# A change to a kernel

A Trainium2 kernel in Tile. Each change is traced through the code before it is run; then its result is given, and at the end why.

## The inputs

From the reference program:

~~~python
D_MODEL = 2048
BATCH = 1
SEQ = 512
DEPTH = 1
PLE_DIM = 256
HG_HEADS = 8
HG_DK = 128
HG_DV = 128
HG_WIDTH = HG_HEADS * HG_DK
HG_CHUNK = 64
MLA_HEADS = 8
MLA_NOPE = 128
MLA_ROPE = 64
MLA_V = 128
MLA_Q_LORA = 512
MLA_KV_LORA = 512
MLA_QK = MLA_NOPE + MLA_ROPE
ROPE_THETA = 10000.0
ATTN_BLOCK = 128
PEER_HEADS = 8
PEER_NKEYS = 128
PEER_N = PEER_NKEYS * PEER_NKEYS
PEER_QDIM = 256
PEER_TOPK = 16
PEER_BLOCK = 128
IN_SIZES = (HG_WIDTH, HG_WIDTH, HG_WIDTH, HG_WIDTH,
            MLA_Q_LORA, MLA_KV_LORA, MLA_ROPE, D_MODEL, D_MODEL)
IN_WIDTH = 4 * HG_WIDTH + MLA_Q_LORA + MLA_KV_LORA + MLA_ROPE + 2 * D_MODEL
NORM_EPS = 1e-6
MASK_VALUE = -1e30
kernel_name = "hybrid_hgrn2_mla_peer_block"
_drawn_inputs = setup_inputs
def setup_inputs(seed: int = 0) -> dict:
    key = jax.random.key(seed)
    ks = jax.random.split(key, 24)
    f32 = jnp.float32
    def nrm(k, shape, scale):
        return jax.random.normal(k, shape, f32) * scale
    def gain(k, shape):
        return 1.0 + 0.05 * jax.random.normal(k, shape, f32)
    L, D = DEPTH, D_MODEL
    return {
        "x": nrm(ks[0], (BATCH, SEQ, D), 1.0),
        "p": nrm(ks[1], (DEPTH, BATCH, SEQ, PLE_DIM), 1.0),
        "positions": jnp.broadcast_to(jnp.arange(SEQ, dtype=jnp.int32), (BATCH, SEQ)),
        "norm_mix": gain(ks[2], (L, D)),
        "w_in": nrm(ks[3], (L, D, IN_WIDTH), D ** -0.5),
        "lb_logits": nrm(ks[4], (DEPTH + 1, HG_WIDTH), 0.5),
        "hg_norm": gain(ks[5], (L, HG_WIDTH)),
        "mla_q_norm": gain(ks[6], (L, MLA_Q_LORA)),
        "mla_kv_norm": gain(ks[7], (L, MLA_KV_LORA)),
        "w_uq": nrm(ks[8], (L, MLA_Q_LORA, MLA_HEADS * MLA_QK), MLA_Q_LORA ** -0.5),
        "w_ukv": nrm(ks[9], (L, MLA_KV_LORA, MLA_HEADS * (MLA_NOPE + MLA_V)), MLA_KV_LORA ** -0.5),
        "w_a": nrm(ks[10], (L, HG_WIDTH, D), HG_WIDTH ** -0.5),
        "w_b": nrm(ks[11], (L, MLA_HEADS * MLA_V, D), (MLA_HEADS * MLA_V) ** -0.5),
        "w_o": nrm(ks[12], (L, D, D), D ** -0.5),
        "norm_ffn": gain(ks[13], (L, D)),
        "peer_wq": nrm(ks[14], (L, D, PEER_HEADS * PEER_QDIM), D ** -0.5),
        "peer_k1": nrm(ks[15], (L, PEER_NKEYS, PEER_QDIM // 2), (PEER_QDIM // 2) ** -0.5),
        "peer_k2": nrm(ks[16], (L, PEER_NKEYS, PEER_QDIM // 2), (PEER_QDIM // 2) ** -0.5),
        "peer_u": nrm(ks[17], (L, PEER_N, D), D ** -0.5),
        "peer_v": nrm(ks[18], (L, PEER_N, D), PEER_HEADS ** -0.5),
        "norm_ple": gain(ks[19], (L, D)),
        "w_pg": nrm(ks[20], (L, D, D), D ** -0.5),
        "w_pe": nrm(ks[21], (L, PLE_DIM, D), PLE_DIM ** -0.5),
        "norm_final": gain(ks[22], (D,)),
    }
def setup_inputs(seed=0):
    import zlib
    import numpy as np
    out = dict(_drawn_inputs(seed))
    spreads = {}
    factors = {'mla_q_norm': 5.445,
     'mla_kv_norm': 4.662,
     'norm_ple': 95.568,
     'hg_norm': 6.267,
     'norm_ffn': 3.33}
    for name, (base, spread) in spreads.items():
        noise = np.random.default_rng([zlib.crc32(name.encode()), seed]).standard_normal(out[name].shape)
        drawn = base * np.exp(spread * noise) if base else spread * noise
        out[name] = __import__('jax').numpy.asarray(drawn.astype(out[name].dtype))
    for name, factor in factors.items():
        out[name] = (out[name] * factor).astype(out[name].dtype)
    return out
~~~

## The kernel

This version passes the check below. Parts that the changes do not touch are left out, as marked.

~~~python
import math
from contextlib import ExitStack
import numpy as np
import concourse.bass as bass
import concourse.tile as tile
from concourse import mybir
from concourse._compat import with_exitstack
F32 = mybir.dt.float32
F32R = mybir.dt.float32r
U32 = mybir.dt.uint32
I32 = mybir.dt.int32
AF = mybir.ActivationFunctionType
OP = mybir.AluOpType
AX = mybir.AxisListType
PSUM = bass.MemoryType.PSUM
DRAM = bass.MemoryType.DRAM
T = 512
D = 2048
KT = 16
NA = 128
NB = T - NA
NJ = 8
RAW, SPLIT = 4, 4
TC = 32
EPS = 1e-6
NEG = -1e30
TWO_PI = 2.0 * math.pi
def _pieces(value, count, bits):
    out, rest = [], value
    for _ in range(count - 1):
        m, e = math.frexp(rest)
        p = math.ldexp(math.floor(m * 2 ** bits), e - bits)
        out.append(p)
        rest -= p
    out.append(float(np.float32(rest)))
    return out
@with_exitstack
def kernel_body(ctx: ExitStack, tc: tile.TileContext, a, dbg=None):
    nc = tc.nc
    dbg = dbg or {}
    V, S, G, TE = nc.vector, nc.scalar, nc.gpsimd, nc.tensor
    def flat(t):
        return t.rearrange("p a b -> p (a b)")
    const = ctx.enter_context(tc.tile_pool(name="const", bufs=1, side="left"))
    ws = ctx.enter_context(tc.tile_pool(name="ws", bufs=1, side="left"))
    tmp = ctx.enter_context(tc.tile_pool(name="tmp", bufs=2, side="left"))
    psA = ctx.enter_context(tc.tile_pool(name="psA", bufs=4, space=PSUM))
    psB = ctx.enter_context(tc.tile_pool(name="psB", bufs=4, space=PSUM))
    dram = ctx.enter_context(tc.tile_pool(name="dram", bufs=1, space=DRAM))
    def acc():
        return psA.tile([128, 512], F32, name="acc")
    def mx():
        return psB.tile([128, 512], F32, name="mx")
    def t2(name="t2", bufs=6):
        return tmp.tile([128, 512], F32, name="t2", bufs=bufs)
    class Ring:
        def __init__(self, pool, n, shape, dt, name):
            self.tiles = [pool.tile(shape, dt, name=f"{name}{i}") for i in range(n)]
            self.at = 0
        def __call__(self):
            t = self.tiles[self.at % len(self.tiles)]
            self.at += 1
            return t
# ... lines 64 to 67 left out
        def __init__(self, src, now=True):
            self.raw, self.parts = [], []
            for h in range(2):
                raw = raws()
                nc.sync.dma_start(raw, src[:, h * 1024:(h + 1) * 1024])
                self.raw.append(raw)
            if now:
                self.split()
        def split(self):
            for raw in self.raw:
                hi, lo = his(), los()
                S.activation(hi, raw, AF.Copy)
                V.tensor_tensor(lo, raw, hi.bitcast(F32), op=OP.subtract)
                self.parts.append((hi, lo))
        def part(self, i, n):
            w = 2048 // n
            h, o = divmod(i * w, 1024)
            hi, lo = self.parts[h]
            return hi[:, o:o + w], lo[:, o:o + w]
    class Ahead:
        def __init__(self, srcs):
            self.srcs = list(srcs)
            self.loaded, self.ready = [], []
            self.load()
            self.load()
            self.split()
        def load(self):
            if self.srcs:
                self.loaded.append(Stream(self.srcs.pop(0), now=False))
        def split(self):
            if self.loaded:
                w = self.loaded.pop(0)
                w.split()
                self.ready.append(w)
        def step(self):
            self.load()
            self.split()
            return self.ready.pop(0)
    def mm3(out, lh, ll, rh, rl, start, stop):
        TE.matmul(out, lhsT=lh, rhs=rh, start=start, stop=False)
        TE.matmul(out, lhsT=lh, rhs=rl, start=False, stop=False)
        TE.matmul(out, lhsT=ll, rhs=rh, start=False, stop=stop)
    def split(hi, lo, src, gain=None):
        if gain is None:
            S.activation(hi, src, AF.Copy)
            V.tensor_tensor(lo, src, hi.bitcast(F32), op=OP.subtract)
        else:
            S.activation(hi, src, AF.Copy, scale=gain)
            V.scalar_tensor_tensor(lo, src, gain, hi.bitcast(F32), op0=OP.mult, op1=OP.subtract)
    def cols_proj(src, xh, xl, kt=KT):
        w = Stream(src)
        ps = acc()
        for k in range(kt):
            mm3(ps, *w.part(k, kt), xh[:, k], xl[:, k], k == 0, k == kt - 1)
        return ps
    def rows_proj(srcs, blocks, before=None):
# ... lines 124 to 136 left out
    def rstd_cols(ss, n, name):
        nb = ss.shape[-1]
        rc = tmp.tile([128, 4], F32, name=name, bufs=1)[:, :nb]
        m = tmp.tile([128, 4], F32, name="rc_m", bufs=1)[:, :nb]
        t = tmp.tile([128, 4], F32, name="rc_t", bufs=1)[:, :nb]
# ... lines 142 to 149 left out
    def sums_over_features(sq):
        ps = mx()
        for b in range(4):
            TE.matmul(ps[:, b:b + 1], lhsT=sq[:, b * 128:(b + 1) * 128], rhs=ones[:, :1],
                      start=True, stop=True)
        return ps[:, :4]
    def rows_of(rc, out):
        nb = rc.shape[-1]
        dg = t2()[:, :nb * 128]
        for b in range(nb):
            V.tensor_scalar(dg[:, b * 128:(b + 1) * 128], ident, rc[:, b:b + 1], None, op0=OP.mult)
        ps = mx()[:, :nb * 128]
        TE.matmul(ps, lhsT=ones, rhs=dg, start=True, stop=True)
        S.activation(out, ps, AF.Copy)
        return out
    class SumSq:
        def __init__(self, acc=None):
            self.acc = tmp.tile([128, T], F32, name="sqacc", bufs=1) if acc is None else acc
            self.n = 0
        def add(self, x):
            if self.n == 0:
                S.activation(self.acc, x, AF.Square)
            else:
                s = t2()
                S.activation(s, x, AF.Square)
                V.tensor_tensor(self.acc, self.acc, s, op=OP.add)
            self.n += 1
    def dump(name, src):
        if name in dbg:
            nc.sync.dma_start(dbg[name], src)
    cst = const.tile([128, 770], F32, name="cst")
# ... lines 181 to 183 left out
    tril = const.tile([128, 128], U32, name="tril")
    gains = const.tile([128, 80], F32, name="gains")
# ... lines 186 to 188 left out
    ones = const.tile([128, 128], F32, name="ones")
    V.memset(ones, 1.0)
    eps = const.tile([128, 1], F32, name="eps")
    V.memset(eps, EPS)
    V.tensor_copy(tril, CM[:, 128:256])
    ga_s = [dram.tile([128, T], F32, name=f"ga{i}") for i in range(16)]
    gb_s = [dram.tile([128, T], F32, name=f"gb{i}") for i in range(16)]
    oa_s = [dram.tile([128, T], F32, name=f"oa{i}") for i in range(8)]
    ob_s = [dram.tile([128, T], F32, name=f"ob{i}") for i in range(8)]
    x1_s = [dram.tile([128, T], F32, name=f"x1s{i}") for i in range(16)]
    sc_s = [dram.tile([128, 2048], F32, name=f"sc{i}") for i in range(4)]
    pe_s = [dram.tile([128, T], F32, name=f"pe{i}") for i in range(16)]
    z_s = dram.tile([128 // NJ, 128, NJ, NB], F32, name="z_s")
    G_s = dram.tile([NB // TC, 128, 128 * TC], F32, name="G_s")
    xpool = tc.alloc_tile_pool(name="xpool", bufs=1, side="right")
    xh = xpool.tile([128, KT, T], F32R, name="xh")
    xl = xpool.tile([128, KT, T], F32R, name="xl")
    def x_chunk(k):
        r = t2()
        nc.sync.dma_start(r, a["xT"][k])
        split(xh[:, k], xl[:, k], r, g_mix[:, k:k + 1])
    xblocks = [(xh[:, :, b * 128:(b + 1) * 128], xl[:, :, b * 128:(b + 1) * 128]) for b in range(4)]
    hg = tc.alloc_tile_pool(name="hg", bufs=1, side="left")
    ss = tmp.tile([128, 4], F32, name="ss", bufs=1)
    ss2 = tmp.tile([128, 2, 4], F32, name="ss2", bufs=1)
    def x_stats():
        for b in range(4):
            for h in range(2):
                xr = raws()
                nc.sync.dma_start(xr, a["x"][b * 128:(b + 1) * 128, h * 1024:(h + 1) * 1024])
                S.activation(xr, xr, AF.Square, accum_out=ss2[:, h, b:b + 1])
        V.tensor_tensor(ss, ss2[:, 0], ss2[:, 1], op=OP.add)
        rc = rstd_cols(ss, D, "rc_mix")
        rr = const.tile([128, T], F32, name="rr_mix")
        rows_of(rc, rr)
        return rc, rr
    def lower_bound(cs):
        lbt = hg.tile([128, 2, 512], F32, name="lbt")
# ... lines 227 to 240 left out
    for i in range(2):
        t = hg.tile([128, 4, 128], F32, name=f"abuf{i}")
# ... lines 243 to 245 left out
    for hh in range(2):
# ... lines 247 to 252 left out
        g_t = hg.tile([128, 4, 512], F32, name="g_t")
        k_t = hg.tile([128, 4, 512], F32, name="k_t")
        v_t = hg.tile([128, 4, 512], F32, name="v_t")
        qT = hg.tile([128, 4, T], F32, name="qT")
        ogT = hg.tile([128, 4, T], F32, name="ogT")
# ... lines 258 to 280 left out
        for h in range(4):
# ... lines 282 to 285 left out
            kT = hg.tile([128, T], F32, name="kT", bufs=4)
# ... lines 287 to 294 left out
        for h in range(4):
            head = hh * 4 + h
            hs = slice(h * 128, (h + 1) * 128)
            e1 = hg.tile([128, 4, 128], F32, name="e1", bufs=2)
            e3 = hg.tile([128, 4, 128], F32, name="e3", bufs=1)
            qe = hg.tile([128, T], F32, name="qe", bufs=1)
            e2 = hg.tile([128, 4, 128], F32, name="e2", bufs=2)
# ... lines 302 to 321 left out
            for n in range(7):
                dS = psB.tile([128, 512], F32, name="mx")
# ... lines 324 to 326 left out
                st = hg.tile([128, 128], F32, name="st", bufs=10)
# ... lines 328 to 354 left out
    def gate_proj(src, dst):
        ps = cols_proj(src, xh, xl)
        t = t2()
        V.tensor_tensor(t, ps, rr_mix, op=OP.mult)
        nc.sync.dma_start(dst, t)
    ml = tc.alloc_tile_pool(name="ml", bufs=1, side="left")
    lat = {}
    for name, src, gain in (("q", "w_mq", g_q), ("kv", "w_mkv", g_kv)):
        ch = ml.tile([128, 4, T], F32R, name=f"ch_{name}")
        cl = ml.tile([128, 4, T], F32R, name=f"cl_{name}")
# ... lines 365 to 372 left out
        rr = ml.tile([128, T], F32, name=f"rr_{name}")
        rows_of(rc, rr)
        lat[name] = (ch, cl, rc, rr)
    cosT = ml.tile([128, T], F32, name="cosT")
    sinT = ml.tile([128, T], F32, name="sinT")
    pos_i = tmp.tile([128, T], I32, name="t2", bufs=6)
# ... lines 379 to 394 left out
    krope = ml.tile([128, T], F32, name="krope")
# ... lines 396 to 411 left out
    for hp in range(4):
        w = Stream(a["w_uq"][hp])
        def lat_cols(c, rh, rl):
            ps = acc()
            s = slice(c * 128, c * 128 + 128)
            for k in range(4):
                hi, lo = w.part(k, 4)
                mm3(ps, hi[:, s], lo[:, s], rh[:, k], rl[:, k], k == 0, k == 3)
            return ps
        qn = ml.tile([128, 2, T], F32, name="qn", bufs=2)
        qr = ml.tile([128, T], F32, name="qr", bufs=2)
        kn = ml.tile([128, 2, T], F32, name="kn", bufs=2)
        vv = ml.tile([128, 4, 256], F32, name="vv", bufs=2)
# ... lines 425 to 446 left out
        for c in range(2):
# ... lines 448 to 450 left out
            for qb in range(4):
# ... lines 452 to 457 left out
                st = tmp.tile([128, 4], F32, name="sm", bufs=4)
# ... lines 459 to 483 left out
    opool = tc.alloc_tile_pool(name="opool", bufs=1, side="right")
    ypool = tc.alloc_tile_pool(name="ypool", bufs=1, side="left")
    oh = opool.tile([128, 16, T], F32R, name="oh")
    ol = opool.tile([128, 16, T], F32R, name="ol")
    for i in range(16):
        r = t2()
        nc.sync.dma_start(r, (oa_s + ob_s)[i])
        split(oh[:, i], ol[:, i], r)
    yh = ypool.tile([128, 16, T], F32R, name="yh")
    yl = ypool.tile([128, 16, T], F32R, name="yl")
    for mt in range(0, 16, 2):
        ps = []
        for src, o in (("w_a", 0), ("w_b", 8)):
            w = Stream(a[src][mt // 2])
            for m in range(2):
                p = acc()
                for k in range(8):
                    mm3(p, *w.part(m * 8 + k, 16), oh[:, o + k], ol[:, o + k], k == 0, k == 7)
                ps.append(p)
        for m in range(2):
            ga, gb = t2(), t2()
            nc.sync.dma_start(ga, ga_s[mt + m])
            nc.sync.dma_start(gb, gb_s[mt + m])
            S.activation(ga, ga, AF.Sigmoid)
            S.activation(gb, gb, AF.Sigmoid)
            V.tensor_tensor(ga, ga, ps[m], op=OP.mult)
            V.tensor_tensor(gb, gb, ps[2 + m], op=OP.mult)
            V.tensor_tensor(ga, ga, gb, op=OP.add)
            split(yh[:, mt + m], yl[:, mt + m], ga)
            dump(f"y{mt + m}", ga)
    opool.release()
    x1pool = tc.alloc_tile_pool(name="x1pool", bufs=1, side="right")
    x1 = x1pool.tile([128, 16, T], F32, name="x1")
    sq = SumSq()
    for mt in range(16):
        r = t2()
        nc.sync.dma_start(r, a["xT"][mt])
        ps = cols_proj(a["w_o"][mt], yh, yl)
        V.tensor_tensor(x1[:, mt], ps, r, op=OP.add)
        sq.add(x1[:, mt])
        nc.sync.dma_start(x1_s[mt], x1[:, mt])
        dump(f"x1{mt}", x1[:, mt])
    ph = x1pool.tile([128, 2, T], F32R, name="ph")
    pl = x1pool.tile([128, 2, T], F32R, name="pl")
    for k in range(2):
        r = t2()
        nc.sync.dma_start(r, a["pT"][k])
        split(ph[:, k], pl[:, k], r)
    for m in range(16):
        if m % 8 == 0:
            w = Stream(a["w_pe"][m // 8])
        pe_ps = mx()
        for k in range(2):
            mm3(pe_ps, *w.part((m % 8) * 2 + k, 16), ph[:, k], pl[:, k], k == 0, k == 1)
        t = t2()
        S.activation(t, pe_ps, AF.Copy)
        nc.sync.dma_start(pe_s[m], t)
    ypool.release()
    hpool = tc.alloc_tile_pool(name="hpool", bufs=1, side="left")
    hBh = hpool.tile([128, 16, NB], F32R, name="hBh")
    hBl = hpool.tile([128, 16, NB], F32R, name="hBl")
    hrow = hpool.tile([128, D], F32, name="hrow")
    rc = rstd_cols(sums_over_features(sq.acc), D, "rc_ffn")
    hApool = tc.alloc_tile_pool(name="hApool", bufs=1, side="left")
    hAh = hApool.tile([128, 16, NA], F32R, name="hAh")
    hAl = hApool.tile([128, 16, NA], F32R, name="hAl")
    rr = rows_of(rc, x1pool.tile([128, T], F32, name="rr_ffn"))
    for c in range(4):
        hT_ps = mx()
        for k in range(4):
            kt = c * 4 + k
            t = t2()
            V.scalar_tensor_tensor(t, x1[:, kt], g_ffn[:, kt:kt + 1], rr, op0=OP.mult, op1=OP.mult)
            split(hAh[:, kt], hAl[:, kt], t[:, :NA])
            split(hBh[:, kt], hBl[:, kt], t[:, NA:])
            TE.transpose(hT_ps[:, k * 128:k * 128 + 128], t[:, :NA], ident)
        S.activation(hrow[:, c * 512:(c + 1) * 512], hT_ps, AF.Copy)
    dump("hrow", hrow)
    x1pool.release()
    gpool = tc.alloc_tile_pool(name="gpool", bufs=1, side="right")
    upool = tc.alloc_tile_pool(name="upool", bufs=1, side="right")
    kk_t = upool.tile([128, 2, 128], F32, name="kk_t")
    nc.scalar.dma_start(kk_t, a["kT"].rearrange("h c k -> c h k"))
    hblocks = [(hAh, hAl)] + [(hBh[:, :, b * 128:(b + 1) * 128], hBl[:, :, b * 128:(b + 1) * 128])
                              for b in range(3)]
    def topk16(val, idx, src, width):
        scr = upool.tile([128, 256], F32, name="scr", bufs=2)
        V.max(val[:, 0:8], src)
        V.max_index(idx[:, 0:8], val[:, 0:8], src)
        V.match_replace(scr[:, :width], val[:, 0:8], src, -3.0e38)
        V.max(val[:, 8:16], scr[:, :width])
        V.max_index(idx[:, 8:16], val[:, 8:16], scr[:, :width])
    scores_A = []
    def topk(b, i1o, i2o, gate):
        t = {}
        def start():
            t["scores"] = upool.tile([128, 16, 128], F32, name="scores")
            if b:
                nc.sync.dma_start(flat(t["scores"]), sc_s[b])
            else:
                scores_A.append(t["scores"])
            for n, shape, dt in (("val", [128, 16, 16], F32), ("idx", [128, 16, 16], U32),
                                 ("idf", [128, 16, 16], F32), ("cv", [128, 8, 16], F32),
                                 ("ci", [128, 8, 16], U32), ("cu", [128, 2, 8, 16], U32),
                                 ("cf", [128, 2, 8, 16], F32), ("sm8", [128, 8], F32)):
                t[n] = upool.tile(shape, dt, name=n)
        def halves(i):
            for k in range(i, i + 2):
                topk16(t["val"][:, k], t["idx"][:, k], t["scores"][:, k], 128)
        def cands(h):
            v4 = t["val"].rearrange("p (h s) k -> p h s k", s=2)
            cand = t2().rearrange("p (h x y) -> p h x y", h=2, x=16)
            for c in range(1):
                V.tensor_tensor(cand[:, c], v4[:, h + c, 0, :, None].to_broadcast([128, 16, 16]),
                                v4[:, h + c, 1, None, :].to_broadcast([128, 16, 16]), op=OP.add)
            for c in range(1):
                topk16(t["cv"][:, h + c], t["ci"][:, h + c], flat(cand[:, c]), 256)
        def decode():
            V.tensor_copy(flat(t["idf"]), flat(t["idx"]))
            V.tensor_scalar(t["cu"][:, 0], t["ci"], 4, None, op0=OP.logical_shift_right)
            V.tensor_scalar(t["cu"][:, 1], t["ci"], 15, None, op0=OP.bitwise_and)
            V.tensor_copy(t["cf"], t["cu"])
        def lookup(s, h0, out):
            i4 = t["idf"].rearrange("p (h s) k -> p h s k", s=2)
            for h in range(h0, h0 + 2):
                eq = t2().rearrange("p (x y) -> p x y", y=16)[:, :16]
                V.tensor_tensor(eq, t["cf"][:, s, h, :, None].to_broadcast([128, 16, 16]),
                                iota[:, None, :16].to_broadcast([128, 16, 16]), op=OP.is_equal)
                V.tensor_tensor(eq, eq, i4[:, h, s, None, :].to_broadcast([128, 16, 16]), op=OP.mult)
                V.tensor_reduce(out[:, h * 16:h * 16 + 16], eq, axis=AX.X, op=OP.add)
        def gates():
            cv = t["cv"]
            g3 = gate.rearrange("p (h k) -> p h k", k=16)
            V.tensor_tensor(g3, cv, cv[:, :, 0:1].to_broadcast([128, 8, 16]), op=OP.subtract)
            S.activation(gate, gate, AF.Exp)
            V.tensor_reduce(t["sm8"], g3, axis=AX.X, op=OP.add)
            V.reciprocal(t["sm8"], t["sm8"])
            V.tensor_tensor(g3, g3, t["sm8"][:, :, None].to_broadcast([128, 8, 16]), op=OP.mult)
        steps = [(0, start)]
        steps += [(2.5, lambda i=i: halves(i)) for i in range(0, 16, 2)]
        steps += [(2.5, lambda h=h: cands(h)) for h in range(8)]
        steps += [(1, decode)]
        steps += [(2, lambda s=s, h=h, o=o: lookup(s, h, o)) for s, o in ((0, i1o), (1, i2o)) for h in (0, 2, 4, 6)]
        steps += [(2, gates)]
        return steps
    gateA = gpool.tile([128, 128], F32, name="gateA")
    eA = gpool.tile([128, 128], U32, name="eA")
    zA = gpool.tile([128, 128], F32, name="zA")
    def prep_A():
        i1 = upool.tile([128, 128], F32, name="i1", bufs=2)
        i2 = upool.tile([128, 128], F32, name="i2", bufs=2)
        def experts():
            V.scalar_tensor_tensor(i1, i1, 128.0, i2, op0=OP.mult, op1=OP.add)
            V.tensor_copy(eA, i1)
            gather(a["peer_u"], 0)
            gather(a["peer_u"], 1)
            dump("eA", eA)
            dump("gateA", gateA)
        return topk(0, i1, i2, gateA) + [(1, experts)]
    rows = Ring(gpool, 2, [128, D], F32, "row")
    in_flight = {}
    def gather(tab, s):
        row = rows()
        G.indirect_dma_start(out=row, out_offset=None, in_=tab,
                             in_offset=bass.IndirectOffsetOnAxis(ap=eA[:, s:s + 1], axis=0))
        in_flight[s] = row
    def dot_u(s):
        row = in_flight.pop(s)
        V.scalar_tensor_tensor(row, row, 1.0, hrow, op0=OP.mult, op1=OP.mult,
                               accum_out=zA[:, s:s + 1])
        if s + 2 < 128:
            gather(a["peer_u"], s + 2)
        else:
            gather(a["peer_v"], s + 2 - 128)
    hkT, nhkT = {}, {}
    after_pe, after_pe_next, hold = [], [], [0]
    def prep_B(b):
        i1 = upool.tile([128, 128], F32, name="i1", bufs=2)
        i2 = upool.tile([128, 128], F32, name="i2", bufs=2)
        gt = upool.tile([128, 128], F32, name="gt", bufs=1)
        def turn():
            hkT[b] = upool.tile([128, 3, 128], F32, name="hkT", bufs=2)
            nhkT[b] = upool.tile([128, 128], F32, name="nhkT", bufs=2)
            def pe():
                ps = mx()
                for n, t in enumerate((i1, i2, gt)):
                    TE.transpose(ps[:, n * 128:n * 128 + 128], t, ident)
                def act():
                    S.activation(flat(hkT[b]), ps[:, :384], AF.Copy)
                    S.activation(nhkT[b], ps[:, :128], AF.Copy, scale=-1.0)
                return act
            after_pe.append(lambda: after_pe_next.append(pe))
            hold[0] = 2
        return topk(b + 1, i1, i2, gt) + [(0, turn)]
    stage = [None]
    def gate_tokens(t0):
        if t0 % TC == 0:
            stage[0] = upool.tile([128, 128, TC], F32, name="stage", bufs=1)
        st = stage[0]
        hot = []
        for i in range(4):
            b, t = divmod(t0 + i, 128)
            l = upool.tile([128, 128], F32, name="ohl", bufs=6)
            r = upool.tile([128, 128], F32, name="ohr", bufs=6)
            S.activation(l, iota, AF.Abs, bias=nhkT[b][:, t:t + 1])
            S.activation(l, l, AF.Relu, scale=-1.0, bias=ones[:, :1])
            V.tensor_scalar(r, iota, hkT[b][:, 1, t:t + 1], hkT[b][:, 2, t:t + 1],
                            op0=OP.is_equal, op1=OP.mult)
            hot.append((l, r))
        def pe():
            ps = mx()
            for i, (l, r) in enumerate(hot):
                TE.matmul(ps[:, i * 128:i * 128 + 128], lhsT=l, rhs=r, start=True, stop=True)
            def act():
                o = t0 % TC
                S.activation(st[:, :, o:o + 4], ps.rearrange("p (t j) -> p j t", t=4), AF.Copy)
                if o == TC - 4:
                    nc.scalar.dma_start(G_s[t0 // TC], flat(st))
            return act
        after_pe.append(pe)
    def merge(*lists):
        order = [((i + 0.5) / len(l), n, i) for n, l in enumerate(lists) for i in range(len(l))]
        return [lists[n][i] for _, n, i in sorted(order)]
    quads = [[(2, lambda t=t: gate_tokens(t)) for t in range(b * 128, (b + 1) * 128, 4)] for b in range(3)]
    first = prep_A()
    work = prep_B(0) + merge(prep_B(1), quads[0]) + merge(prep_B(2), quads[1]) + quads[2]
    total = sum(c for c, _ in work)
    ordered = tc.manual_schedule()
    ordered.__enter__()
    NU = 128
    NGRP = 128 // NJ
    ahead = Ahead([a["wq"][cg, q] for cg in range(4) for q in range(4)] + [a["uT"][j] for j in range(NU)]
                  + [a["vB"][divmod(n, 8)] for n in range(128)] + [a["w_pg"][i] for i in range(16)])
    first.pop(0)[1]()
    def scores_evac(ps):
        qs = []
        for b in range(4):
            q = t2()
            S.activation(q, ps[b], AF.Copy)
            qs.append(q)
        return qs
    def scores_turn(qs):
        out = []
        for q in qs:
            qT_ps = mx()
            for i in range(4):
                s = slice(i * 128, i * 128 + 128)
                TE.transpose(qT_ps[:, s], q[:, s], ident)
            q2 = t2()
            V.tensor_copy(q2, qT_ps)
            out.append(q2)
        return out
    def scores_mul(cg, q2s):
        for b, q2 in enumerate(q2s):
            sc_ps = mx()
            for i in range(4):
                s = slice(i * 128, i * 128 + 128)
                TE.matmul(sc_ps[:, s], lhsT=q2[:, s], rhs=kk_t[:, i % 2], start=True, stop=True)
            if b == 0:
                S.activation(flat(scores_A[0][:, cg * 4:cg * 4 + 4]), sc_ps, AF.Copy)
            else:
                sc = t2()
                S.activation(sc, sc_ps, AF.Copy)
                nc.scalar.dma_start(sc_s[b][:, cg * 512:(cg + 1) * 512], sc)
    by_group = [[first[2 * cg], first[2 * cg + 1], first[8 + 2 * cg], first[9 + 2 * cg]] for cg in range(4)]
    rest = first[16:]
    pending = None
    for cg in range(4):
        ps = [acc() for _ in range(4)]
        for kq in range(4):
            w = ahead.step()
            if kq == 3 and cg:
                for _, f in by_group[cg - 1]:
                    f()
            for k in range(4):
                hi, lo = w.part(k, 4)
                kt = kq * 4 + k
                for b, (bh, bl) in enumerate(hblocks):
                    TE.matmul(ps[b], lhsT=bh[:, kt], rhs=hi, start=kt == 0, stop=False)
                    TE.matmul(ps[b], lhsT=bh[:, kt], rhs=lo, start=False, stop=False)
                    TE.matmul(ps[b], lhsT=bl[:, kt], rhs=hi, start=False, stop=kt == KT - 1)
            if cg and kq == 0:
                pending = scores_turn(pending)
            if cg and kq == 1:
                scores_mul(cg - 1, pending)
        pending = scores_evac(ps)
    hApool.release()
    spent = 0.0
    late = []
    NF = 5
    dots = list(range(128))
    def finish(z, j):
        zg = t2()[:, :NB]
        S.activation(zg, z, AF.Gelu)
        nc.scalar.dma_start(z_s[j // NJ, :, j % NJ], zg)
    upool_open = True
    zts = gts = ahs = als = None
    NQ = 4
    aT, parts_in = {}, {}
    def act_load(grp, q):
        js = slice(q * NQ, (q + 1) * NQ)
        zt, gt = zts(), gts()
        nc.sync.dma_start(zt, z_s[grp, :, js])
        o = (grp * NJ + q * NQ) * TC
        nc.sync.dma_start(gt.rearrange("p t j i -> p t (j i)"),
                          G_s.rearrange("t p x -> p t x")[:, :, o:o + NQ * TC])
        parts_in[grp, q] = (zt, gt)
    def act_mul(grp, j):
        zt, gt = parts_in[grp, j // NQ]
        zj = zt[:, j % NQ].rearrange("p (t i) -> p t i", i=TC)
        V.tensor_tensor(zj, zj, gt[:, :, j % NQ], op=OP.mult)
    def act_split(grp, j):
        zt, _ = parts_in[grp, j // NQ]
        aT[grp, j] = (ahs(), als())
        split(*aT[grp, j], zt[:, j % NQ])
    for j in range(NU):
        cur = ahead.step()
        for f in late:
            f()
        late = []
        if j == 2:
            for _, f in by_group[3]:
                f()
        elif 2 < j < NF:
            for _, f in rest[:5] if j == 3 else rest[5:]:
                f()
        elif j >= NF:
            n = j + 1 - NF
            hold[0] = max(0, hold[0] - 1)
            while work and spent < total * n / (NU - 6 - NF) and not hold[0]:
                c, f = work.pop(0)
                f()
                spent += c
            while dots and 128 - len(dots) < 128 * n / (NU - 1 - NF):
                dot_u(dots.pop(0))
        z = acc()[:, :NB]
        for k in range(KT):
            mm3(z, *cur.part(k, KT), hBh[:, k], hBl[:, k], k == 0, k == KT - 1)
        late.append(lambda z=z, j=j: finish(z, j))
        if j == 0:
            pending = scores_turn(pending)
        if j == 1:
            scores_mul(3, pending)
        todo = after_pe + after_pe_next
        after_pe.clear()
        after_pe_next.clear()
        for f in todo:
            g = f()
            if g:
                late.append(g)
        if not work and upool_open and j >= NU - 4:
            for f in late[1:]:
                f()
            late = late[:1]
            upool.release()
            upool_open = False
            vwA = tc.alloc_tile_pool(name="vwA", bufs=1, side="right")
            zts = Ring(vwA, 2, [128, 4, NB], F32, "zt")
            gts = Ring(vwA, 2, [128, NB // TC, 4, TC], F32, "gt")
            vwB = tc.alloc_tile_pool(name="vwB", bufs=1, side="right")
            ahs = Ring(vwB, NJ, [128, NB], F32R, "ah")
            als = Ring(vwB, NJ, [128, NB], F32R, "al")
            for q in range(NJ // NQ):
                act_load(0, q)
        elif not upool_open:
            for _ in range(4):
                if len(aT) < NJ:
                    q = len(aT)
                    act_mul(0, q)
                    act_split(0, q)
    for f in late:
        f()
    assert not work and not dots and not upool_open
    dump("zA", zA)
    hpool.release()
    V_ = tc.alloc_tile_pool(name="vpool", bufs=1, side="left")
    outA = V_.tile([128, D], F32, name="outA")
    x2 = V_.tile([128, 16, T], F32, name="x2")
    accT = x2[:, :, NA:]
    coef = V_.tile([128, 128], F32, name="coef")
    vwC = tc.alloc_tile_pool(name="vwC", bufs=1, side="left")
    for r, name in ((ahs, "ah"), (als, "al")):
        r.tiles = [r.tiles[(r.at + i) % NJ] for i in range(NJ)]
        r.tiles = r.tiles + [vwC.tile([128, NB], F32R, name=f"{name}x{i}") for i in range(NJ)]
        r.at = NJ
    assert len(aT) == NJ
    def axpy_v(s):
        row = in_flight.pop(s)
        if s == 0:
            V.tensor_scalar(outA, row, coef[:, 0:1], None, op0=OP.mult)
        else:
            V.scalar_tensor_tensor(outA, row, coef[:, s:s + 1], outA, op0=OP.mult, op1=OP.add)
        if s + 2 < 128:
            gather(a["peer_v"], s + 2)
    S.activation(coef, zA, AF.Gelu)
    V.tensor_tensor(coef, coef, gateA, op=OP.mult)
    def add_up(ps, d, first):
        if first:
            S.activation(accT[:, d], ps, AF.Copy)
        else:
            V.tensor_tensor(accT[:, d], accT[:, d], ps, op=OP.add)
    def v_products(cur, grp, half):
        ps = acc()[:, :NB]
        for j in range(NJ):
            mm3(ps, *cur.part(half * NJ + j, 2 * NJ), *aT[grp, j], j == 0, j == NJ - 1)
        return ps
    late = []
    axpys = list(range(128))
    NV = (NGRP - 1) * 8
    for grp in range(NGRP - 1):
        for dp in range(8):
            n = grp * 8 + dp
            if dp % NQ == 0:
                act_load(grp + 1, dp // NQ)
            cur = ahead.step()
            for f in late:
                f()
            late = []
            act_mul(grp + 1, dp)
            while axpys and 128 - len(axpys) < 128 * (n + 1) / NV:
                axpy_v(axpys.pop(0))
            act_split(grp + 1, dp)
            for half in range(2):
                ps = v_products(cur, grp, half)
                f = lambda ps=ps, d=dp * 2 + half, first=grp == 0: add_up(ps, d, first)
                if half:
                    late.append(f)
                else:
                    f()
    assert not axpys
    dump("outA", outA)
    vwB.release()
    vwA.release()
    gpool.release()
    tl = tc.alloc_tile_pool(name="tl", bufs=1, side="right")
    x2h = [tl.tile([128, T], F32R, name=f"x2h{d}") for d in range(16)]
    x2l = [tl.tile([128, T], F32R, name=f"x2l{d}") for d in range(16)]
    sq = SumSq()
    def finish_x2(d, ps, oT, x1t):
        S.activation(x2[:, d, :NA], oT, AF.Copy)
        add_up(ps, d, False)
        V.tensor_tensor(x2[:, d], x2[:, d], x1t, op=OP.add)
        sq.add(x2[:, d])
        split(x2h[d], x2l[d], x2[:, d], g_ple[:, d:d + 1])
        dump(f"x2{d}", x2[:, d])
    for dp in range(8):
        cur = ahead.step()
        for f in late:
            f()
        late = []
        x1t, ps = [], []
        for half in range(2):
            x1t.append(t2())
            nc.sync.dma_start(x1t[-1], x1_s[dp * 2 + half])
        for half in range(2):
            ps.append(v_products(cur, NGRP - 1, half))
        oT = mx()
        for half in range(2):
            d = dp * 2 + half
            TE.transpose(oT[:, half * 128:half * 128 + 128], outA[:, d * 128:(d + 1) * 128], ident)
            late.append(lambda d=d, h=half, ps=ps, oT=oT, x1t=x1t:
                        finish_x2(d, ps[h], oT[:, h * 128:h * 128 + 128], x1t[h]))
    for f in late:
        f()
    late = []
    vwC.release()
    fl = tc.alloc_tile_pool(name="fl", bufs=1, side="left")
    rr_fin = fl.tile([128, T], F32, name="rr_fin")
    sq_fin = SumSq(fl.tile([128, T], F32, name="sq_fin"))
    def gated(mt, ps, pe, s):
        t = t2()
        V.tensor_tensor(t[:, s], ps, rr[:, s], op=OP.mult)
        S.activation(t[:, s], t[:, s], AF.Sigmoid)
        V.tensor_tensor(t[:, s], t[:, s], pe[:, s], op=OP.mult)
        V.tensor_tensor(x2[:, mt, s], x2[:, mt, s], t[:, s], op=OP.add)
    def scaled(mt, s):
        S.activation(x2[:, mt, s], x2[:, mt, s], AF.Copy, scale=g_fin[:, mt:mt + 1])
    def epilogue(mt, ps, pe):
        gated(mt, ps, pe, slice(0, T))
        sq_fin.add(x2[:, mt])
        scaled(mt, slice(0, T))
    for mt in range(16):
        pe = t2()
        nc.sync.dma_start(pe, pe_s[mt])
        cur = ahead.step()
        for f in late:
            f()
        late = []
        if mt < 15:
            ps = acc()
            for k in range(KT):
                mm3(ps, *cur.part(k, KT), x2h[k], x2l[k], k == 0, k == KT - 1)
                if mt == 0 and k == 7:
                    rc = rstd_cols(sums_over_features(sq.acc), D, "rc_ple")
            if mt == 0:
                rr = rows_of(rc, fl.tile([128, T], F32, name="rr_ple"))
            late.append(lambda mt=mt, ps=ps, pe=pe: epilogue(mt, ps, pe))
    H = T // 2
    def last_norm(h, ps, pe):
        s = slice(h * H, h * H + H)
        gated(15, ps, pe, s)
        q = t2()
        S.activation(q[:, s], x2[:, 15, s], AF.Square)
        scaled(15, s)
        sums = mx()
        for b in range(2):
            bs = slice(h * H + b * 128, h * H + b * 128 + 128)
            TE.matmul(sums[:, b:b + 1], lhsT=sq_fin.acc[:, bs], rhs=ones[:, :1], start=True, stop=False)
            TE.matmul(sums[:, b:b + 1], lhsT=q[:, bs], rhs=ones[:, :1], start=False, stop=True)
        rows_of(rstd_cols(sums[:, :2], D, f"rc_fin{h}"), rr_fin[:, s])
        for c in range(4):
            for m in range(4 * c, 4 * c + 4):
                e = G if m % 3 == 2 else V
                e.tensor_tensor(x2[:, m, s], x2[:, m, s], rr_fin[:, s], op=OP.mult)
            nc.sync.dma_start(a["out"].rearrange("m p t -> p m t")[:, 4 * c:4 * c + 4, s], x2[:, 4 * c:4 * c + 4, s])
    halves_ps = []
    for h in range(2):
        ps = acc()[:, :H]
        s = slice(h * H, h * H + H)
        for k in range(KT):
            mm3(ps, *cur.part(k, KT), x2h[k][:, s], x2l[k][:, s], k == 0, k == KT - 1)
        halves_ps.append(ps)
    for h in range(2):
        last_norm(h, halves_ps[h], pe)
    ordered.__exit__(None, None, None)
    fl.release()
    V_.release()
    tl.release()
def _layout(i):
    def arr(n):
        return np.asarray(i[n])
    def cols(w, kt=KT):
        m = w.shape[1] // 128
        return np.ascontiguousarray(w.reshape(kt, 128, m, 128).transpose(2, 1, 0, 3)).reshape(m, 128, kt * 128)
    def rows(w):
        c = w.shape[1] // 512
        return np.ascontiguousarray(
            w.reshape(4, 4, 128, c, 512).transpose(3, 0, 2, 1, 4)).reshape(c, 4, 128, 2048)
    def lat(w):
        return np.ascontiguousarray(w.reshape(4, 128, 512).transpose(1, 0, 2)).reshape(128, 2048)
    def gain(g):
        return np.ascontiguousarray(g.reshape(-1, 128).T)
# ... lines 1026 to 1055 left out
    def pairs(w, kt, n):
        c = cols(w, kt)
        return np.ascontiguousarray(c.reshape(-1, n, 128, kt * 128).transpose(0, 2, 1, 3)).reshape(-1, 128, 2048)
# ... lines 1059 to 1075 left out
    same = (t[:, None] // 64) == (t[None, :] // 64)
# ... lines 1077 to 1088 left out
def kernel(**inputs):
# ... lines 1090 to 1094 left out
    for name, arr in _layout(inputs).items():
        arr = np.ascontiguousarray(arr)
        arrays[f"in_{name}_dram"] = arr
        aps[name] = nc.dram_tensor(f"in_{name}_dram", arr.shape, mybir.dt.from_np(arr.dtype),
                                   kind="ExternalInput").ap()
    aps["out"] = nc.dram_tensor("out_0_dram", (16, 128, T), F32, kind="ExternalOutput").ap()
# ... lines 1101 to 1106 left out
~~~

## The check

Each version is built for the chip and then run in the instruction-level simulator with its race detector on. The run must end, and the outputs must be finite and agree with the reference within bounds. A version can fail by a data race, a semaphore race, a deadlock, NaN or inf, wrong values, a read of memory that it has not written, or a refusal by the build. The simulator fills memory that was never written with NaN and refuses most reads of bytes that still belong to an earlier tile. Tile gives a tile its slot at its first write; tiles of one tag take their slots in the order in which the code first writes them, while other ready work may be reordered; a deadlock over slots is found when the kernel is built. The race detector takes semaphore waits and drains, with what follows from them, as order. Queue order serves between TensorE's matmuls and transposes, except in the row-tile case below; on another engine it does not order a compute instruction's write after an earlier compute instruction's read, whatever the distance. It also counts as data races, when nothing orders them, two engines on one PSUM bank and 32-partition quadrant, reads included; two matmuls from different row tiles of one tiling mode into one bank and quadrant; and two Pool instructions in which different Q7 cores both read or both write the same 16 partitions, the cores being counted from each operand's start partition. A wait on an engine's compute instruction covers its earlier compute instructions. Most reads of SBUF or PSUM bytes last written under another tensor's name are refused, padding included.

## Change 1, to the kernel above

~~~diff
--- before.py
+++ after.py
@@ -701,6 +701,8 @@
                     nc.scalar.dma_start(G_s[t0 // TC], flat(st))
             return act
         after_pe.append(pe)
+        if t0 % TC == TC - 4:
+            hold[0] = 2
     def merge(*lists):
         order = [((i + 0.5) / len(l), n, i) for n, l in enumerate(lists) for i in range(len(l))]
         return [lists[n][i] for _, n, i in sorted(order)]
~~~

### Trace

1. The diff has one hunk.
   - `gate_tokens` gains `if t0 % TC == TC - 4: hold[0] = 2`, after `after_pe.append(pe)`.
   - It touches only the Python list `hold`, so no operand, shape or space changes.
   - What moves is the `j` at which items of `work` are traced. The tiles involved are `ohl`, `ohr` (`bufs=6`), `mx` (`bufs=4`), `stage` (`bufs=1`) and `hkT`/`nhkT`.

2. What does the hold do? Each trip with `j >= NF` runs `hold[0] = max(0, hold[0] - 1)`, and the loop needs `not hold[0]`. A set to 2 stops the rest of this trip and all of the next. The trip after that catches up until `spent` reaches `total * n / 117`. Neither setter can shorten the other's hold, because both run only when it is 0. `turn` still has its two trips before `hkT` is read. That part closes.

3. Costs.
   - One `topk` is 0 + 8·2.5 + 8·2.5 + 1 + 8·2 + 2 = 59.
   - One `quads[b]` is 32·2 = 64.
   - The total is 3·59 + 3·64 = 369, or 3.154 per trip.
   - Merge 2 starts at spent 182 and `quads[2]` at 305.

4. Does `work` still empty in time? The third group of `quads[2]` ends at spent 353, with n = 112. Then 113 is blocked, 114 runs four quads (361), 115 one, 116 two, and 117 the last one (367 < 369). That is j = 121, before the release at `j >= NU - 4`. The late hold is harmless, and `assert not work` would be met.

5. How many quads can one trip hold? The turn of `prep_B(2)` has fraction 27.5/28 = 0.982, and the last quad of `quads[1]` (`t0 = 252`) has 0.984.
   - Quad 23 of `quads[1]` runs at n = 88 (275 < 277.5) and now holds n = 89.
   - n = 90 catches up to 285. Then n = 92 reaches 291, 93 reaches 295, 94 reaches 297, 95 reaches 301, and 96 reaches 303.
   - n = 97 runs `turn` and n = 98 is blocked.
   - Before the change, n = 99 (target 312.2) ran 303→313, which is five quads.
   - Now n = 99 runs only `t0 = 252`. Since 252 % 32 = 28, it sets the hold again, so n = 100 is blocked.
   - n = 101 (j = 105) has target 318.5. From 305 it runs 307, 309, …, 319, which is seven quads, `t0` = 256 to 280. The next holding quad is 284, so none of these stops the loop.

6. Elsewhere, for comparison: after `turn` of `prep_B(1)`, n = 62 has target 195.5 from 182. Prep items are interleaved there, so only four quads run. The seven at n = 101 are the extreme found.

7. Do seven quads fit the slots? The loop calls all seven `gate_tokens` first. ACT therefore has 28 `ohl` writes in its stream, and DVE 28 `ohr` writes. The `pe` functions follow after `z`. Each `act` goes into `late`, which is traced in trip j = 106, behind those 28 writes on ACT. `tc.manual_schedule()` encloses this region, and the Trainium skill states that ScalarE's queue is strict FIFO.

8. Running the slots:
   - `ohl` tile n needs tile n − 6 released by its matmul. Tiles 7–22 need tiles 1–16, which are quads 1–4.
   - Quads 1–4's `pe` take the four `mx` slots. Those are free, since the last user, `t0 = 252`, was evacuated in trip n = 100. These matmuls can run.
   - Tile 23 (third of quad 6) needs tile 17, the first of quad 5, so it needs quad 5's `pe`.
   - Quad 5's `ps = mx()` is a fifth tile and needs quad 1's slot. That is freed only by quad 1's `S.activation(st[:, :, o:o + 4], ...)`, which sits on ACT behind tile 23.
   - ACT waits for PE and PE waits for ACT. DVE stalls likewise at `ohr` tile 23.

9. Does the same argument wrongly condemn the earlier five quads? Quad 5's tiles 17–20 need 11–14, which are quads 3 and 4. ACT finishes those writes, goes on to `late` and frees `mx` for `pe` 5. So five passes and six or more closes the cycle. This agrees with the passing code.

10. Could an earlier evacuation break the cycle? Inside the `j` loop, `late` is drained only at the start of a trip, `for f in late: f()`, or at the `upool` release at j ≥ 124. Neither falls inside j = 105. Only moving ACT work ahead of its traced order would avoid the cycle, and the manual schedule stands against that.

11. Forecast: values, bounds and semaphores raise no fault. The first failure is the slot cycle at j = 105 between `ohl`/`ohr` and `mx`, independent of timing and found while the kernel is built. The one reservation is the unprinted behaviour of `manual_schedule`.

Verdict before the run: it deadlocks (chance of passing: 9 in 100).

### Result

The version deadlocked.

~~~text
DeadlockException: Deadlock detected!
Tile ohr_19624 (needed by I-19627, InstTensorScalarPtr from kernel.py::690) is waiting for a slot of tag 'ohr' (without tag= or offset=, a tile's tag is its name) of pool 'upool' (bufs=6); all of that tag's slots are held by ohr_19594, ohr_19599, ohr_19604, ohr_19609, ohr_19614, ohr_19619.
Tile mx_19726 (needed by I-19727, InstMatmult from kernel.py::696) is waiting for a slot of tag 'mx' (without tag= or offset=, a tile's tag is its name) of pool 'psB' (bufs=4); all of that tag's slots are held by mx_19706, mx_19711, mx_19716, mx_19721.
Tile ohl_19623 (needed by I-19625, InstActivation from kernel.py::688) is waiting for a slot of tag 'ohl' (without tag= or offset=, a tile's tag is its name) of pool 'upool' (bufs=6); all of that tag's slots are held by ohl_19593, ohl_19598, ohl_19603, ohl_19608, ohl_19613, ohl_19618.
If the tiles on a line above must be live at the same time, raise bufs= for their tag or give some of them another tag.
  line 1103, in kernel: with _tile.TileContext(nc) as tc:
~~~

## Trying a fix

Step 8 found it: seven quads at j = 105 leave `ohl_19623` and `ohr_19624` waiting for a matmul release, while the fifth `pe`'s `mx_19726` waits for evacuations queued behind them. A repair must keep the hold and bound quads per trip by the four `mx` slots.

~~~diff
--- before.py
+++ after.py
@@ -813,5 +813,5 @@
             n = j + 1 - NF
             hold[0] = max(0, hold[0] - 1)
-            while work and spent < total * n / (NU - 6 - NF) and not hold[0]:
+            while work and spent < total * n / (NU - 6 - NF) and not hold[0] and len(after_pe) < 4:
                 c, f = work.pop(0)
                 f()
~~~

Four `pe` functions fit the four `mx` slots, already evacuated by `late`, so every `ohl` and `ohr` slot is released without a fifth. The risk is a backlog. From n = 101, spent goes 313, 321 with a hold, then 329 at 104, 345 at 109 and 361 at 114. It reaches 369 at n = 117, j = 121, before the pool release. Item order stays the same, so a hidden second fault is unlikely. Chance of passing: 92 in 100.

The patched version passed the check.

The run confirms that `len(after_pe) < 4` ends the cycle, and the diff leaves the hold in place; the run does not confirm the backlog figures, and the patched version was not run on a chip. It cures the fault. "must ... bound quads per trip by the four `mx` slots" is too strong: by step 9, five quads pass. Given up is some catch-up: with four pending, prep items wait too, as at n = 62, where `spent` now stops at 195.

## Why change 1 failed

The rule that decides the case comes from the order of the code, which `tc.manual_schedule()` keeps on each engine, and its slot counts, under Tile's first-write rule: when all of a trip's quads are traced before any `pe`, and every `act` after them, the trip's `ohl` and `ohr` tiles must get their slots without a matmul whose `mx` slot only those `act` copies free. The fifth `mx` tile itself may wait for such a copy, as it does with five quads.

In the passing kernel only `turn` held, so the largest catch-up traced was five quads, which still fits.

On a chip. The build stops while the instructions are being ordered, so no program exists and nothing reaches a chip.

The trace in hindsight. Step 8 decided it, on the seven quads counted in step 5.

The recounts hold: total 369, target 318.5 at n = 101, seven quads (`t0` 256 to 280), four at n = 62, and five as the passing limit. The message does not name the trip; it is derived.

One false count is in step 7, "28 `ohl` writes": there are 28 `ohl` tiles, but two `S.activation` calls each, so 56 ACT writes. The cycle is unchanged.

The doubt over `manual_schedule` is settled for this case: the builder did not move the `act` copies ahead. The patched version passed, so no second fault was hidden behind the first.

To carry over. When a change delays queued work that a loop later catches up on, count the most items one trip can then trace. Where their tiles exceed `bufs`, follow each wait for a slot to the work that releases it, and see whether that work needs something queued behind the waiting write on the same engine.
